# A change to a kernel

A Trainium2 kernel in raw Bass. Each change is traced through the code before it is run; then its result is given, and at the end why.

## The inputs

From the reference program:

~~~python
D_MODEL = 2048
BATCH = 1
SEQ = 256
DEPTH = 1
GRID_W = 64
CTX_LEN = 256
EPS = 1e-6
RWKV_HEADS = 16
RWKV_HEAD = 64
RWKV_DIM = RWKV_HEADS * RWKV_HEAD
DECAY_LORA = 96
AAA_LORA = 96
GATE_LORA = 256
N_DIR = 2
DECAY_SCALE = math.exp(-0.5)
LNX_EPS = 64e-5
MLA_HEADS = 16
Q_LORA = 512
KV_LORA = 512
QK_NOPE = 128
QK_ROPE = 64
V_HEAD = 128
ROPE_THETA = 10000.0
ATTN_SCALE = (QK_NOPE + QK_ROPE) ** -0.5
Q_BLOCK = 128
D_FF = 5632
CONV_W = 3
N_BRANCH = 2
RWKV_IN = 3 * RWKV_DIM + N_DIR * DECAY_LORA + N_DIR * AAA_LORA + GATE_LORA
MLA_IN = Q_LORA + KV_LORA + QK_ROPE
GATE_IN = N_BRANCH * D_MODEL
D_IN = RWKV_IN + MLA_IN + GATE_IN
RWKV_SPLITS = [RWKV_DIM, 2 * RWKV_DIM, 3 * RWKV_DIM,
               3 * RWKV_DIM + N_DIR * DECAY_LORA,
               3 * RWKV_DIM + N_DIR * (DECAY_LORA + AAA_LORA)]
DEPTH_2 = 2
D_POOL = D_MODEL // 2
D_ATTN = D_MODEL // 2
D_MIX = D_POOL + D_ATTN
POOL_WINDOWS = (2, 4, 8, 16)
N_POOL_GROUPS = len(POOL_WINDOWS)
O_POOL_V = 0
def setup_inputs(seed=0):
    out = dict(first_inputs(seed))
    for name, value in second_inputs(seed + 1).items():
        if name != "x":
            out[name + "_2"] = value
    return out
def setup_inputs(seed=0):
    import zlib
    import numpy as np
    out = dict(_drawn_inputs(seed))
    spreads = {}
    factors = {'norm_mix_pre': 4.66,
     'norm_mix_post': 8.0,
     'norm_ffn_pre': 6.715,
     'norm_ffn_post': 8.0,
     'rwkv_k_k': 46.211,
     'rwkv_k_a': 6.018,
     'rwkv_lnx_w': 38.494,
     'rwkv_lnx_b': 37.079,
     'mla_q_norm': 8.0,
     'mla_kv_norm': 8.0,
     'gate_b': 8.0,
     'ffn_conv_b': 8.0,
     'norm_w_2': 4.159,
     'pool_scale_2': 6.495,
     'q_norm_w_2': 8.0,
     'k_norm_w_2': 8.0,
     'lambda_q1_2': 3.711,
     'lambda_k1_2': 23.709,
     'lambda_k2_2': 7.969,
     'subln_w_2': 42.324}
    for name, (base, spread) in spreads.items():
        noise = np.random.default_rng([zlib.crc32(name.encode()), seed]).standard_normal(out[name].shape)
        drawn = base * np.exp(spread * noise) if base else spread * noise
        out[name] = __import__('jax').numpy.asarray(drawn.astype(out[name].dtype))
    for name, factor in factors.items():
        out[name] = (out[name] * factor).astype(out[name].dtype)
    return out
~~~

## The kernel

This version passes the check below. Parts that the changes do not touch are left out, as marked.

~~~python
from contextlib import ExitStack
import numpy as np
import concourse.bass as bass
from concourse import mybir
F32 = mybir.dt.float32
F32R = mybir.dt.float32r
ACT = mybir.ActivationFunctionType
ALU = mybir.AluOpType
AX = mybir.AxisListType
P = 128
D = 2048
DC = D // P
TOK = 256
T2 = 2 * TOK
N = 512
# ... lines 16 to 30 left out
LA = 3
ADA_RAW = 3
ADA_HEAD = 8
HALF = D // 2
PHASES = [("ckv", 1, 16, 4, 3), ("kpe", 1, 16, 1, 0), ("cq", 1, 16, 4, 3), ("mla", 8, 8, 7, 7),
          ("kv", 4, 16, 4, 3), ("r", 2, 16, 4, 3), ("lora", 1, 16, 4, 3), ("gl", 1, 16, 2, 1),
          ("rwkv", 8, 0, 0, 0), ("gate", 8, 16, 4, 3), ("rproj", 4, 8, 4, 3), ("mproj", 4, 16, 4, 3),
          ("wout", 4, 16, 4, 3), ("ffn0", 1, 32, 8, 6), ("ffn", 10, 48, 8, 18), ("ffn1", 1, 16, 0, 12)]
# ... lines 39 to 46 left out
        c, b, d = c + n * nc_, b + n * nb, d + n * nd
    return chunk, block, done
C0, B0, D1 = _bases()
# ... lines 50 to 56 stand in the diff
       ("conv_w0", 44), ("conv_w1", 44), ("conv_w2", 44), ("conv_b", 44), ("q_norm", 4), ("kv_norm", 4),
       ("mu", 30), ("b_ada_2", 96), ("norm_2", 32), ("pool_scale", 16), ("qn_2", 2), ("kn_2", 2),
       ("subln", 2), ("lambda", 8)]
# ... lines 60 to 64 left out
CONST = [("ident", 128), ("ones", 128), ("bones", 128), ("bmean", 128), ("sel", 8), ("eps", 2), ("one", 1),
# ... lines 66 to 98 left out
    put("eps", np.tile(np.array([[EPS, LNX_EPS]], np.float32), (P, 1)))
# ... lines 100 to 129 left out
def head_constants():
    c = np.zeros((P, HCOLS), np.float32)
    half, row = np.arange(P) // 64, np.arange(P) % 32
# ... lines 133 to 138 left out
def at(labels, label, it=0, base=0):
    return base + it * len(labels) + labels.index(label) + 1
# ... lines 141 to 147 left out
def build(nc, A, out):
    ctx = ExitStack()
    with ctx:
# ... lines 151 to 153 left out
        def sb(name, shape, kb, dt=F32):
            return nc.alloc_sbuf_tensor_at(name, shape, dt, offset=SBUF0 + int(kb * 1024))
        psum = ctx.enter_context(nc.psum_tensor("psum", [P, 8, 512], F32))
        PS = [psum[:, i, :] for i in range(8)]
# ... lines 158 to 175 left out
        D0 = 70
# ... lines 177 to 188 left out
        oT = sb("oT", [P, 16, TOK], D0 + 90)
# ... lines 190 to 209 left out
        cond_l = sb("cond_l", [P, 2, D], D0 + 121.75)
        junk_l = sb("junk_l", [P, 2, HALF], D0 + 113.75)
# ... lines 212 to 242 left out
        fin = sb("fin", [P, 2, TOK], D0 + 114)
# ... lines 244 to 246 left out
        yacc = sb("yacc", [P, TOK], D0 + 120)
# ... lines 248 to 255 left out
        y_all = sb("y_all", [P, 9, TOK], D0 + 128)
        g_rwkv = sb("g_rwkv", [P, DC, TOK], D0 + 0)
        g_mla = sb("g_mla", [P, DC, TOK], D0 + 32)
        yhi = sb("yhi", [P, 8, TOK], D0 + 64, F32R)
        ylo = sb("ylo", [P, 8, TOK], D0 + 72, F32R)
        ohi = sb("ohi", [P, DC, TOK], D0 + 16, F32R)
        olo = sb("olo", [P, DC, TOK], D0 + 48, F32R)
        mrg = sb("mrg", [P, DC, TOK], D0 + 105.75)
        mhi = sb("mhi", [P, DC, TOK], D0 + 0, F32R)
        mlo = sb("mlo", [P, DC, TOK], D0 + 32, F32R)
# ... lines 266 to 284 left out
        nsq6 = sb("nsq6", [P, 2, T2], D0 + 84)
        nrs6 = sb("nrs6", [P, T2], D0 + 80)
        mix = sb("mix", [P, DC, T2], D0 + 64)
# ... lines 288 to 293 stand in the diff
        sq2 = sb("sq2", [P, 4, T2], D0 + 120)
        rope2 = sb("rope2", [P, 2, TOK], D0 + 128)
        rs2 = sb("rs2", [P, T2], D0 + 130)
# ... lines 297 to 305 left out
        def C(name, a=0, b=None):
            w = dict(CONST)[name]
            return con[:, COFF[name] + a:COFF[name] + (w if b is None else b)]
        def H(name, rows=slice(0, P)):
# ... lines 310 to 314 left out
        ident, ones, bones, bmean, rot = C("ident"), C("ones"), C("bones"), C("bmean"), C("rot")
# ... lines 316 to 336 left out
        cond_in2 = sem("cond_in2")
# ... lines 338 to 366 left out
        rw_pe = sem("rw_pe")
        rw_act = sem("rw_act")
        rw_dve = sem("rw_dve")
        def scan_steps(*more):
            return [f"Z{d}{i}" for i in range(1, 7) for d in range(2)] + list(more)
        FIRST_PE = ["kn", "w0", "w1", "a0", "a1", "kx", "al0"]
        FIRST_ACT = ["sq", "kn", "nx", "w0", "w1", "a0", "a1", "E0", "E1", "dc"]
        FIRST_DVE = ["rc", "L0", "L1", "kd", "kk", "bt", "abk0", "abk1", "rs", "I0"]
        RW_PE = ["be0", "trv", "al1", "B01", "ta0", "B11", "X01", "Y01", "tb0", "X11", "Y11", "be1"]
# ... lines 376 to 380 left out
        RW_ACT = ["v", "ta0", "X01", "Y01", "tb0", "X11", "Y11", "sq", "X02", "Y02", "tk0", "X12", "Y12", "sd", "kn"]
        RW_ACT += ["ta1", "X03", "Y03", "w0", "X13", "Y13", "tb1", "w1", "a0", "nx", "X04", "Y04", "tk1", "X14", "Y14", "a1", "E0", "P10"]
        RW_ACT += ["P11", "Y05", "Y15", "gs", "E1", "WU0", "WU1", "yc", "dc"]
        RW_DVE = ["I1", "B01", "B11", "ar0", "B02", "B12", "ce", "ar1", "B03", "B13", "rc", "out", "L0", "B04", "B14", "L1", "kd"]
        RW_DVE += ["B05", "B15", "kk", "bv", "bt", "abk0", "W0", "W1", "abk1", "GH0", "Q", "GH1"] + scan_steps("I0", "rs")
        LAST_PE, LAST_ACT, LAST_DVE = ["mn", "vr"], ["sd"], ["ce", "out"]
        RW_END = len(FIRST_DVE) + 8 * len(RW_DVE) + len(LAST_DVE)
        SCAN = [[0, 1, 2, 3, 4, 5, 6, 7], [3, 2, 1, 0, 7, 6, 5, 4]]
        s_hi = sem("s_hi")
        s_lo = sem("s_lo")
        mg_done = sem("mg_done")
# ... lines 392 to 403 left out
        x2_in = sem("x2_in")
# ... lines 405 to 410 left out
        sg_done = sem("sg_done")
        at_pe = [sem(f"at_pe{l}") for l in range(2)]
        at_act = [sem(f"at_act{l}") for l in range(2)]
        at_dve = [sem(f"at_dve{l}") for l in range(2)]
# ... lines 415 to 425 left out
        AT_PE, AT_ACT, AT_DVE = [[], []], [[], []], [[], []]
# ... lines 427 to 463 left out
        def _(sp):
            def seg(view, c0, lc0, nch):
                for r in range(nch // 2):
                    lc = lc0 + 2 * r
                    src = view(r)
                    c = c0 + lc
                    if not isinstance(c, int) or c >= 2 * RAW:
                        sp.wait_ge(w_lo, c - 2 * RAW + 2)
                    slot = (lc // 2) % RAW
                    sp.dma_start(raw[:, slot, :, 0:src.shape[2]], src).then_inc(raw_in[slot], 16)
# ... lines 474 to 548 left out
        def _(pool):
            for i in range(4):
                pool.dma_start(xT[:, 4 * i:4 * i + 4, :], A["xT"][:, 4 * i:4 * i + 4, :]).then_inc(xT_in[i], 16)
            def reduce_in(n0, n1):
                for m in range(n0 // 2, n1 // 2):
                    if m >= 2:
                        pool.wait_ge(red_done, 2 * m - 2)
                    pool.dma_start(red_raw[m % 2][:, :], A["w_adaT"][m // 2 * P:m // 2 * P + P, m % 2 * HALF:m % 2 * HALF + HALF]).then_inc(red_in[m % 2], 16)
# ... lines 557 to 564 left out
            pool.dma_start(o_keep, oT[:, :, :]).then_inc(o_saved, 16)
# ... lines 566 to 593 left out
            pool.wait_ge(red_done, RED_EARLY)
# ... lines 595 to 612 left out
            def pair(it, snap, last):
# ... lines 614 to 617 left out
                pool.wait_ge(rw_dve, it * len(RW_DVE) + len(FIRST_DVE))
# ... lines 619 to 633 left out
                pool.wait_ge(rw_dve, at(RW_DVE, "bv", it, len(FIRST_DVE)))
# ... lines 635 to 644 left out
            pool.wait_ge(rw_dve, len(FIRST_DVE) + 8 * len(RW_DVE))
# ... lines 646 to 649 left out
            pool.wait_ge(rw_dve, RW_END)
            pool.dma_start(oT[:, :, :], o_keep).then_inc(o_in, 16)
            pool.wait_ge(ada_used, 8 * (ADA_HEAD + 24))
            reduce_in(RED_EARLY, RED_EARLY + 4)
# ... lines 654 to 665 stand in the diff
            pool.dma_start(hcon[:, :], A["hconsts"]).then_inc(hcon_in, 16)
            pool.wait_ge(hcon_in, 16)
            pool.wait_ge(crow_in, 16)
            for l in range(2):
# ... lines 670 to 678 left out
                pool.wait_ge(at_dve[l], 2 * len(AT_DVE[l]))
                pool.dma_start(xall[:, :, :], x2_keep).then_inc(x2_in, 16)
                pool.wait_ge(x2_in, 16 * l + 16)
        @block.tensor
        def _(pe):
# ... lines 684 to 702 left out
            def seg(c0, lc0, nch, b0, nblk, product, each=True, ready=None, between=None, parts=None):
                for k in range(nch):
                    slot = (lc0 + k) % HL
                    pe.wait_ge(w_lo, c0 + lc0 + k + 1)
                    if ready is not None:
                        pe.wait_ge(n_lo, ready + k + 1)
                    if parts and k % parts[1] == 0:
                        pe.wait_ge(s_lo, parts[0] + k // parts[1] + 1)
                    for m in range(nblk):
                        if k == 0 and callable(each):
                            each(m)
                        elif k == 0 and each:
                            pe.wait_ge(blk_free, b0 + m - 3)
                        pairs, dst, first = product(m, k, slot)
                        for i, (l, r) in enumerate(pairs):
                            mm = pe.matmul(dst, l, r, start=(k == 0 and i == 0 and first), stop=(k == nch - 1 and i == 2),
                                           skip_group_check=True)
                        if k == nch - 1 and m < nblk - 1:
                            mm.then_inc(blk_done, 1)
                    mm.then_inc(w_used, 1)
                    if between:
                        between(k)
            def rows(xhi, xlo, T, bank=0):
                def product(m, k, slot):
                    wh, wl = whi[:, slot, m * P:m * P + P], wlo[:, slot, m * P:m * P + P]
                    return [(wh, xhi(k)), (wh, xlo(k)), (wl, xhi(k))], PS[bank + m][:, 0:T], True
                return product
            h2 = rows(lambda k: hhi[:, :, k, :], lambda k: hlo[:, :, k, :], T2)
            h1 = rows(lambda k: hhi[:, 1, k, :], lambda k: hlo[:, 1, k, :], TOK)
            def total(n, j, of, src, bank=5, squares=None):
# ... lines 733 to 736 left out
                pe.matmul(PS[bank][:, 0:src.shape[-1]], ones, src, start=(j == 0), stop=(j == of - 1)).then_inc(n_mm, 1)
# ... lines 738 to 898 left out
            for it in range(8):
# ... lines 900 to 1095 left out
                for i in range(4, 8):
                    for d in range(2):
                        c = SCAN[d][i] - 4
# ... lines 1099 to 1110 stand in the diff
                for it in range(4):
                    seg(C0[name] + it * n, 0, n, B0[name] + it * 4, 4, x_, parts=(split, 4))
            def out_steps(g):
                for m in range(4):
                    total(WO, 4 * g + m, DC, nsqw[:, g % 2, m, :], 5, g + 1)
            for it in range(4):
                seg(C0["wout"] + it * 16, 0, 16, B0["wout"] + it * 4, 4, rows(lambda k: mhi[:, k, :], lambda k: mlo[:, k, :], TOK), parts=(6, 4),
                    between=lambda k: k == 12 and it > 0 and out_steps(it - 1))
# ... lines 1119 to 1121 left out
            f1 = rows(lambda k: fhi[:, k, :], lambda k: flo[:, k, :], TOK)
            f1_up = rows(lambda k: fhi[:, k, :], lambda k: flo[:, k, :], TOK, 4)
            ud = [rows(lambda k: uhi[:, k, :], lambda k: ulo[:, k, :], TOK, b) for b in (4, 0)]
# ... lines 1125 to 1132 left out
            for it in range(10):
                c, b = C0["ffn"] + it * 48, B0["ffn"] + it * 8
                seg(c, 0, 16, b, 4, f1, False, between=lambda k: k == 3 and pe.wait_ge(blk_free, b))
                down(c, 16, it, b)
                seg(c, 32, 16, b + 4, 4, f1_up, lambda m: pe.wait_ge(dn_free, it * 16 + 8 + m + 1),
                    between=lambda k: k == 3 and pe.wait_ge(dn_free, it * 16 + 16))
# ... lines 1139 to 1150 left out
            for l in range(2):
# ... lines 1152 to 1155 left out
                T = T2 if l == 0 else TOK
                t0 = T2 - T
# ... lines 1158 to 1181 left out
                def heads(it):
                    c, b0 = C0[f"qkv{'ab'[it]}{l}"], B0[f"qkv{'ab'[it]}{l}"]
                    def norms(k):
                        if k == 4:
# ... lines 1186 to 1188 left out
                            else:
                                pe.wait_ge(at_dve[l], len(AT_DVE[l]))
                        for b in {4: (0, 1, 2), 8: (3, 4, 5), 12: (6, 7)}.get(k, ()):
                            pe.wait_ge(blk_free, b0 + b + 1)
                            if b >= 3:
                                pe.wait_ge(at_dve[l], at(AT_DVE[l], f"t{b - 3}", it))
# ... lines 1195 to 1204 left out
                def attention(it, k):
                    def spread(i):
# ... lines 1207 to 1209 left out
                        if i >= 4:
                            pe.wait_ge(at_dve[l], at(AT_DVE[l], f"f{QK_HEADS[i - 4]}", it))
                        done(pe.matmul(PS[4 + i % 4][:, ts], H("spread_k" if b >= 4 else "spread_q", rows_), rs2[rows_, ts], start=True, stop=True,
                                       tile_position=(32 * (b % 4), 0)))
                    def scores(u):
                        h, t = units[u]
                        if u == 0:
                            pe.wait_ge(at_dve[l], at(AT_DVE[l], "f7", it))
# ... lines 1218 to 1224 left out
                    def turn(u):
                        pe.wait_ge(at_dve[l], at(AT_DVE[l], f"a{u}", it))
# ... lines 1227 to 1238 left out
                    if k in HEADS_AT[l]:
                        j = 4 * HEADS_AT[l].index(k)
                        pe.wait_ge(at_dve[l], at(AT_DVE[l], "rc", it))
# ... lines 1242 to 1249 left out
                    if k == SUMS_AT[l]:
                        pe.wait_ge(at_act[l], at(AT_ACT[l], "o3", it))
                        for h in range(4):
                            mm = pe.matmul(PS[4][32 * h:32 * h + 32, t0:T2], H("sum_o"), qk[:, h, t0:T2], start=True, stop=True, tile_position=(0, 32 * h))
                        done(mm)
                    if k == SPREAD_AT[l]:
                        pe.wait_ge(at_dve[l], at(AT_DVE[l], "rco", it))
                        for h in range(4):
                            rows_ = slice(32 * h, 32 * h + 32)
                            done(pe.matmul(PS[4 + h][:, t0:T2], H("spread_o", rows_), rs2[rows_, t0:T2], start=True, stop=True, tile_position=(32 * h, 0)))
                def gates(name, it):
                    for j in range(2):
                        seg(C0[f"{name}{l}"] + j * 16, 0, 16, B0[f"{name}{l}"] + j * 4, 4, hl, between=lambda k: attention(it, 16 * j + k))
                seg(C0[f"poolv{l}"], 0, 16, B0[f"poolv{l}"], 4, hl, ready=(2 + l) * DC + 8)
                seg(C0[f"poolv{l}"] + 16, 0, 16, B0[f"poolv{l}"] + 4, 4, hl, between=lambda k: pooled(0, k))
                heads(0)
                gates("poolg", 0)
# ... lines 1267 to 1273 stand in the diff
        def _(act):
            own = Own(act, act_own)
            def hi(c0, lcs, width=N):
                for lc in lcs:
                    c = c0 + lc
                    if lc % 2 == 0:
                        act.wait_ge(raw_in[(lc // 2) % RAW], 2 * c0 + 16 * (lc // 8 + 1))
                    if not isinstance(c, int) or c >= HL:
                        act.wait_ge(w_used, c - HL + 1)
                    act.activation(whi[:, lc % HL, 0:width], raw[:, (lc // 2) % RAW, lc % 2, 0:width], ACT.Copy).then_inc(w_hi, 1)
            def ada_take(g):
                act.wait_ge(ada_used, g * 8 + 8)
                act.activation(ada_sb[:, :], PS[4][:, 0:256], ACT.Copy).then_inc(ada_out, 1)
# ... lines 1287 to 1292 left out
            def square(n, j, src, dst):
                if j >= 2:
                    act.wait_ge(n_mm, M0[n] + j - 1)
                act.activation(dst, src, ACT.Square).then_inc(n_sq, 1)
            def root(n, dst, bank, width, steps=None):
                act.wait_ge(n_mm, M0[n + 1] if steps is None else M0[n] + steps)
                act.activation(dst, PS[bank][:, 0:dst.shape[-1]], ACT.Sqrt, bias=C("eps", 0, 1), scale=1.0 / width).then_inc(n_std, 1)
            def split(n, T, buf, dst):
                for k in range(n):
                    act.wait_ge(n_f32, nf[0] + 1)
                    act.activation(dst(k), like(buf[:, 1 + na[0] % 2, 0:T], dst(k)), ACT.Copy).then_inc(n_hi, 1)
                    na[0] += 1
                    nf[0] += 1
            def shifted_split(T, buf, shift, dst, after, width=N, then=None):
                for k in range(DC):
# ... lines 1308 to 1320 left out
                    act.activation(dst(k), like(f, dst(k)), ACT.Copy).then_inc(n_hi, 1)
# ... lines 1322 to 1346 left out
            for m in range(4):
                block_done(c + 16, D1["ckv"], m, 4)
                act.activation(ckv[:, m, :], PS[m][:, :], ACT.Copy).then_inc(blk_free, 1)
# ... lines 1350 to 1353 left out
            act.activation(kpe[:, :], PS[4][:, :], ACT.Copy).then_inc(blk_free, 1)
# ... lines 1355 to 1492 left out
            def first_done(ins, label):
                assert FIRST_ACT[first_n[0]] == label, label
                first_n[0] += 1
                ins.then_inc(rw_act, 1)
            fp = lambda n: act.wait_ge(rw_pe, at(FIRST_PE, n))
            fd = lambda n: act.wait_ge(rw_dve, at(FIRST_DVE, n))
# ... lines 1499 to 1506 left out
            for it in range(8):
                pe_at = lambda n: act.wait_ge(rw_pe, at(RW_PE, n, it, len(FIRST_PE)))
                dve_at = lambda n: act.wait_ge(rw_dve, at(RW_DVE, n, it, len(FIRST_DVE)))
# ... lines 1510 to 1512 left out
                def done(ins, label):
                    assert RW_ACT[step[0]] == label, (RW_ACT[step[0]], label)
                    step[0] += 1
                    ins.then_inc(rw_act, 1)
# ... lines 1517 to 1574 left out
                done(act.activation(gsb[:, :], PS[5][:, 0:TOK], ACT.Copy), "gs")
                decays(done, 1, dve_at)
                solved(0)
                solved(1)
                ada_take(it * 3 + ADA_HEAD + 2)
                pe_at("YZ")
# ... lines 1581 to 1620 stand in the diff
                    block_done(c + 16, D1["wout"] + it * 3, m, 4)
                    act.activation(wo[:, 4 * it + m, :], PS[m][:, 0:TOK], ACT.Copy).then_inc(blk_free, 1)
            out_squares(3)
# ... lines 1624 to 1629 left out
            def gate_out(c_end, d0):
                for m in range(4):
                    block_done(c_end, d0, m, 4)
                    act.activation(gpad[:, m, 1:TOK + 1], PS[m][:, 0:TOK], ACT.Copy).then_inc(blk_free, 1)
            def gelu(g, c):
                hi(c, range(16 + LA, 20 + LA))
                for m in range(4):
                    act.wait_ge(cv_done, g * 4 + m + 1)
                    act.activation(ge[:, m, :], ge[:, m, :], ACT.Gelu_apprx_tanh, bias=Vd("conv_b", g * 4 + m)).then_inc(ge_done, 1)
                    hi(c, range(20 + 2 * m + LA, 22 + 2 * m + LA))
            def u_split(b):
                for m in range(4):
                    act.wait_ge(blk_free, b + m + 1)
                    act.activation(uhi[:, m, :], ge[:, m, :], ACT.Copy).then_inc(u_hi, 1)
# ... lines 1644 to 1685 left out
            for l in range(2):
# ... lines 1687 to 1691 left out
                T = T2 if l == 0 else TOK
                t0 = T2 - T
# ... lines 1694 to 1696 left out
                for it in range(2):
                    c = C0[f"poolv{l}"] + it * 16
                    hi(c, range(LA if it else LA + 14, 16 + LA))
                    for m in range(4):
# ... lines 1701 to 1703 left out
                        if l == 0:
                            act.activation(xp[:, m, :, 16:16 + TOK], PS[m][:, :].rearrange("p (s t) -> p s t", t=TOK), ACT.Copy).then_inc(blk_free, 1)
                        else:
                            act.activation(xp[:, m, 1, 16:16 + TOK], PS[m][:, 0:TOK], ACT.Copy).then_inc(blk_free, 1)
                def done(ins):
                    ins.then_inc(at_act[l], 1)
                def heads(it):
# ... lines 1711 to 1718 left out
                    for i in range(3):
# ... lines 1720 to 1723 left out
                        else:
                            if l:
                                act.wait_ge(at_dve[l], at(AT_DVE[l], "z", it))
# ... lines 1727 to 1735 left out
                        for m in range(4):
                            block_done(c + 16 * i + 16, d0 + 3 * i, m, 4)
                            ts = slice(t0 if i == 0 else 0, T2)
                            dst = qk[:, 4 * i + m, ts] if i < 2 else v2[:, m, :]
                            act.activation(dst, PS[m][:, 0:dst.shape[1]], ACT.Copy).then_inc(blk_free, 1)
# ... lines 1741 to 1743 left out
                def attention(it, k):
# ... lines 1745 to 1750 left out
                    for u in units_at(l, k, 2):
                        nk = 2 if units[u][1] < 2 else 4
                        act.wait_ge(at_pe[l], at(AT_PE[l], f"T{u}", it))
                        done(act.activation(aTs[:, u % 2, 0:nk, :], PS[6][:, 0:nk * P].rearrange("p (k q) -> p k q", q=P), ACT.Copy))
                    for u in units_at(l, k, 0):
                        nk = TOK if units[u][1] < 2 else T2
                        act.wait_ge(at_dve[l], at(AT_DVE[l], f"mx{u}", it))
# ... lines 1758 to 1760 left out
                        act.activation(pr[:, i, 0, 0:nk], PS[4][:, 0:nk], ACT.Exp, bias=smx2[:, s + 2:s + 3], scale=DIFF_SCALE,
                                       accum_out=smx2[:, s + 4:s + 5])
                        done(act.activation(pr[:, i, 1, 0:nk], PS[5][:, 0:nk], ACT.Exp, bias=smx2[:, s + 3:s + 4], scale=DIFF_SCALE,
                                            accum_out=smx2[:, s + 5:s + 6]))
                    if k == SUMS_AT[l]:
                        act.wait_ge(at_pe[l], at(AT_PE[l], "no", it))
                        done(act.activation(rs2[:, t0:T2], PS[4][:, t0:T2], ACT.Sqrt, bias=C("eps", 0, 1), scale=1.0 / P))
                def gates(name, it):
                    for k in range(32):
# ... lines 1770 to 1775 stand in the diff
                            if n >= 4:
                                act.wait_ge(sg_done, n - 3)
                            act.activation(stmp[:, m, 0:T], PS[m][:, 0:T], ACT.Silu).then_inc(blk_free, 1)
                        attention(it, k)
                heads(0)
# ... lines 1781 to 1800 stand in the diff
        def _(dve):
            own = Own(dve, dve_own)
            def lo(c0, lcs, width=N):
                for lc in lcs:
                    dve.wait_ge(w_hi, c0 + lc + 1)
                    dve.tensor_tensor(wlo[:, lc % HL, 0:width], raw[:, (lc // 2) % RAW, lc % 2, 0:width],
                                      whi[:, lc % HL, 0:width].bitcast(F32), ALU.subtract).then_inc(w_lo, 1)
# ... lines 1808 to 1816 left out
            def ada_bias(g, mod, bias, n):
                dve.wait_ge(ada_fin, g + 1)
                dve.tensor_tensor(mod[:, bass.ds(n, 4), :], PS[4][:, 256:264].rearrange("p (m j) -> p m j", j=2),
                                  Vd(bias, n, 4).unsqueeze(2).to_broadcast([P, 4, 2]), ALU.add).then_inc(mod_ready, 1)
# ... lines 1821 to 1829 left out
            def rest(T, buf, dst, upto_):
                while rest.n < upto_:
# ... lines 1832 to 1834 left out
                    dve.tensor_tensor(d[0], like(buf[:, d[2], 0:T], d[0]), d[1].bitcast(F32), ALU.subtract).then_inc(n_lo, 1)
                    rest.n += 1
            rest.n, rest.dst = 0, {}
            def modulated(T, src, buf, rs, hi_of, lo_of, after, width=N, first=None):
                for k in range(DC):
# ... lines 1840 to 1846 left out
                    dve.tensor_tensor(buf[:, i % 2, 0:T], src(k), rs[:, 0:T], ALU.mult).then_inc(n_tt, 1)
# ... lines 1848 to 1853 left out
            def gained(n, T, src, buf, rs, g, hi_of, lo_of):
                for k in range(n):
# ... lines 1856 to 1860 left out
                    dve.scalar_tensor_tensor(buf[:, 1 + i % 2, 0:T], src(k), g(k), rs[:, 0:T], ALU.mult, ALU.mult).then_inc(n_f32, 1)
# ... lines 1862 to 1953 left out
            def shift(m, mu, n, dst, latents=False):
                s = slice(1, 2) if latents else slice(0, 2)
                dve.wait_ge(blk_free, n[0])
                src = pad[:, m, s, :]
# ... lines 1958 to 1962 left out
            def lo_reduced(c, cond, junk, n, skip=0, width=N, after=N):
                for i in range(skip, 16):
                    lo(c, (LA + i,), after if LA + i >= 16 else width)
                    for _ in range((i - skip + 1) * n // (16 - skip) - (i - skip) * n // (16 - skip)):
                        reduced(lo_reduced.n, cond, junk)
                        lo_reduced.n += 1
# ... lines 1969 to 2101 left out
            for it in range(8):
                step = [0]
                pe_at = lambda n: dve.wait_ge(rw_pe, at(RW_PE, n, it, len(FIRST_PE)))
                act_at = lambda n: dve.wait_ge(rw_act, at(RW_ACT, n, it, len(FIRST_ACT)))
                def done(ins, label):
                    assert RW_DVE[step[0]] == label, (RW_DVE[step[0]], label)
                    step[0] += 1
                    ins.then_inc(rw_dve, 1)
                    dve.wait_ge(rw_dve, at(RW_DVE, label, it, len(FIRST_DVE)))
# ... lines 2111 to 2183 left out
                    else:
                        inverse_step(own.then if i < 6 else lambda ins: done(ins, "I0"), 0, i - 2)
                scaled_r(done)
# ... lines 2187 to 2218 stand in the diff
                    TT(mrg[:, n, :], PS[m][:, 0:TOK].unsqueeze(1), g_rwkv[:, n, :], ALU.mult).then_inc(blk_free, 1)
# ... lines 2220 to 2226 stand in the diff
                    TT(g_mla[:, n, :], PS[m][:, 0:TOK].unsqueeze(1), g_mla[:, n, :], ALU.mult).then_inc(blk_free, 1)
                    dve.wait_ge(blk_free, B0["mproj"] + it * 4 + m + 1)
                    t = TT(mrg[:, n, :], mrg[:, n, :], g_mla[:, n, :], ALU.add)
# ... lines 2230 to 2239 stand in the diff
                rs = nrs3
                norm_scale(n, nrs3[:, :])
                if ready:
                    ready()
                for k in range(DC):
                    if k % 4 == 0:
                        own.then(TT(src[:, k:k + 4, :], src[:, k:k + 4, :], rs[:, 0:TOK].unsqueeze(1).to_broadcast([P, 4, TOK]), ALU.mult))
                    STT(dst(k), src[:, k, :], cf[:, k:k + 1], x1[:, k, :], ALU.mult, ALU.add).then_inc(x1_done, 1)
# ... lines 2248 to 2264 left out
            def gated(c_end, d0, g):
# ... lines 2266 to 2269 left out
                for m in range(4):
                    dve.wait_ge(u_hi, g * 4 + m + 1)
                    TT(ulo[:, m, :], ge[:, m, :], uhi[:, m, :].bitcast(F32), ALU.subtract).then_inc(u_lo, 1)
# ... lines 2273 to 2306 left out
            dve.wait_ge(red_done, RED_ALL)
            for l in range(2):
# ... lines 2309 to 2323 left out
                T = T2 if l == 0 else TOK
                t0 = T2 - T
# ... lines 2326 to 2348 left out
                def pooled(it, g):
                    dve.wait_ge(pw_mm, 4 * l + it * 2 + g + 1)
                    for j in range(2):
                        k = it * 4 + g * 2 + j
                        TS(mix[:, k, t0:T2], PS[5 + j][:, 0:T], V("pool_scale", 8 * l + k), None, ALU.mult).then_inc(pm_done, 1)
# ... lines 2354 to 2358 left out
                def done(ins, label, it):
                    ins.then_inc(at_dve[l], 1)
                    dve.wait_ge(at_dve[l], at(AT_DVE[l], label, it))
# ... lines 2362 to 2396 left out
                def attention(it, k):
# ... lines 2398 to 2422 left out
                    if k == SUMS_AT[l] + 1:
                        dve.wait_ge(at_act[l], at(AT_ACT[l], "rto", it))
                        done(dve.reciprocal(rs2[:, t0:T2], rs2[:, t0:T2]), "rco", it)
                    if k == SPREAD_AT[l]:
                        for h in range(4):
                            n = it * 4 + 8 + h
                            dve.wait_ge(at_pe[l], at(AT_PE[l], f"co{h}", it))
                            done(STT(mix[:, n, t0:T2], mix[:, n, t0:T2], sub2[:, l:l + 1], PS[4 + h][:, t0:T2], ALU.mult, ALU.mult), f"fo{h}", it)
                def gates(name, it):
                    def gated(j):
                        for m in range(4):
                            dve.wait_ge(blk_free, B0[f"{name}{l}"] + j * 4 + m + 1)
                            n = it * 8 + j * 4 + m
                            TT(mix[:, n, t0:T2], mix[:, n, t0:T2], stmp[:, m, 0:T], ALU.mult).then_inc(sg_done, 1)
                    for k in range(32):
                        lo(C0[f"{name}{l}"] + 16 * (k // 16), (LA + k % 16,))
# ... lines 2439 to 2444 stand in the diff
                    lo(C0[f"poolv{l}"] + 16, (LA + i,))
                    pool_steps(0, i)
                heads(0)
                dve.wait_ge(pm_done, 8 * l + 8)
                gates("poolg", 0)
# ... lines 2450 to 2465 stand in the diff
                        gate = lambda j: mod2[:, bass.ds(it * 4 + 48 * l + 32 + m, 1), j:j + 1].rearrange("p a b -> p (a b)")
                        if l == 0:
                            own.then(STT(xall[:, n, 0:TOK], PS[m][:, 0:TOK].unsqueeze(1), gate(1), xall[:, n, 0:TOK], ALU.mult, ALU.add))
                        STT(xall[:, n, TOK:T2], PS[m][:, T - TOK:T].unsqueeze(1), gate(0), xall[:, n, TOK:T2], ALU.mult, ALU.add).then_inc(blk_free, 1)
# ... lines 2470 to 2529 left out
~~~

## The check

Each version is built for the chip and then run in the instruction-level simulator with its race detector on. The run must end, and the outputs must be finite and agree with the reference within bounds. A version can fail by a data race, a semaphore race, a deadlock, NaN or inf, wrong values, a read of memory that it has not written, or a refusal by the build. The simulator fills memory that was never written with NaN and refuses most reads of bytes that still belong to an earlier tile.

## Change 1, to the kernel above

~~~diff
--- before.py
+++ after.py
@@ -50,7 +50,7 @@
 RED_FIRST = 8
 RED_KV0, RED_KV, RED_R, RED_GL, RED_GATE, RED_WOUT = 0, 16, 6, 8, 6, 8
 RED_EARLY = RED_KV0 + 3 * RED_KV + 2 * RED_R + RED_KV + RED_GL
-RED_MID = RED_EARLY + 8 * RED_GATE + 4 * RED_WOUT
+RED_MID = RED_EARLY + 7 * RED_GATE + 4 * RED_WOUT
 RED_ALL = 256
 RED_FFN = [10 if i < RED_ALL - RED_MID - 90 else 9 for i in range(10)]
 VEC = [("b_ada", 96), ("mix_pre", 16), ("mix_post", 16), ("ffn_pre", 16), ("ffn_post", 16), ("gate_b", 32),
@@ -288,6 +288,8 @@
         mixhi = sb("mixhi", [P, DC, T2], D0 + 0, F32R)
         mixlo = sb("mixlo", [P, DC, T2], D0 + 32, F32R)
         qk = sb("qk", [P, 8, T2], D0 + 96)
+        mixhi0 = sb("mixhi0", [P, 2, T2], D0 + 96, F32R)
+        mixlo0 = sb("mixlo0", [P, 2, T2], D0 + 100, F32R)
         v2 = sb("v2", [P, 4, N], D0 + 112)
         pr = sb("pr", [P, 3, 2, T2], D0 + 120)
         aTs = sb("aTs", [P, 2, 4, P], D0 + 132)
@@ -654,12 +656,12 @@
             pool.wait_ge(s_lo, 2)
             pool.dma_start(cond_l[:, :, :], cond_keep).then_inc(cond_in2, 16)
             pool.wait_ge(o_in, 16)
-            reduce_in(RED_EARLY + 4, RED_EARLY + 8 * RED_GATE + 4)
+            reduce_in(RED_EARLY + 4, RED_EARLY + 7 * RED_GATE + 4)
             pool.wait_ge(cond_in2, 16)
             pool.wait_ge(s_lo, 2 + 4)
             pool.dma_start(x1[:, :, :], A["xT"][:, :, TOK:T2]).then_inc(x1_in, 16)
             pool.wait_ge(x1_in, 16)
-            reduce_in(RED_EARLY + 8 * RED_GATE + 4, RED_ALL)
+            reduce_in(RED_EARLY + 7 * RED_GATE + 4, RED_ALL)
             pool.wait_ge(u_lo, 44)
             pool.wait_ge(red_done, RED_ALL)
             pool.dma_start(xall[:, :, 0:TOK], A["ctx_2T"]).then_inc(crow_in, 16)
@@ -1099,12 +1101,21 @@
                         for h in range(2):
                             mm = pe.matmul(PS[2 + c % 2][HS[h], ch(c // 2)], state(d, i)[HS[h], :], qt[d][HS[h], ch(c)], start=False, stop=(i == 7 and d == 1), skip_group_check=True)
                 done(mm, "YZ")
-            pe.wait_ge(rw_act, 8 * len(RW_ACT) + len(FIRST_ACT))
-            pe.matmul(PS[7][:, 0:TOK], bmean, yacc[:, :], start=True, stop=True).then_inc(rw_pe, 1)
-            pe.wait_ge(rw_dve, at(LAST_DVE, "ce", 0, 8 * len(RW_DVE) + len(FIRST_DVE)))
-            pe.matmul(PS[7][:, 0:TOK], bmean, fin[:, 1, :], start=True, stop=True).then_inc(rw_pe, 1)
-            pe.wait_ge(rw_dve, RW_END)
-            for it in range(8):
+            RW_ACT_END, RW_DVE_END = 8 * len(RW_ACT) + len(FIRST_ACT), 8 * len(RW_DVE) + len(FIRST_DVE)
+            def gate_free(m):
+                if m == 0:
+                    pe.wait_ge(rw_dve, RW_DVE_END)
+                if m == 2:
+                    pe.wait_ge(rw_act, RW_ACT_END)
+            def last_norm(k):
+                if k == 0:
+                    pe.wait_ge(rw_act, RW_ACT_END)
+                    pe.matmul(PS[7][:, 0:TOK], bmean, yacc[:, :], start=True, stop=True).then_inc(rw_pe, 1)
+                if k == 2:
+                    pe.wait_ge(rw_dve, at(LAST_DVE, "ce", 0, RW_DVE_END))
+                    pe.matmul(PS[7][:, 0:TOK], bmean, fin[:, 1, :], start=True, stop=True).then_inc(rw_pe, 1)
+            seg(C0["gate"], 0, 16, B0["gate"], 4, h1, each=gate_free, between=last_norm)
+            for it in range(1, 8):
                 seg(C0["gate"] + it * 16, 0, 16, B0["gate"] + it * 4, 4, h1)
             for name, n, xh, xl, split in (("rproj", 8, yhi, ylo, 0), ("mproj", 16, ohi, olo, 2)):
                 x_ = rows(lambda k: xh[:, k, :], lambda k: xl[:, k, :], TOK)
@@ -1267,7 +1278,7 @@
                 heads(1)
                 gates("attng", 1)
                 pe.wait_ge(at_dve[l], 2 * len(AT_DVE[l]))
-                xm = rows(lambda k: mixhi[:, k, t0:T2], lambda k: mixlo[:, k, t0:T2], T)
+                xm = rows(lambda k: (mixhi0 if k < 2 else mixhi)[:, k, t0:T2], lambda k: (mixlo0 if k < 2 else mixlo)[:, k, t0:T2], T)
                 for it in range(4):
                     seg(C0[f"out{l}"] + it * 16, 0, 16, B0[f"out{l}"] + it * 4, 4, xm, parts=(10 + 8 * l, 2))
         @block.scalar
@@ -1581,40 +1592,52 @@
                 done(act.activation(yacc[:, :].rearrange("p (b e c) -> p b e c", e=2, c=CH), psum[:, 2:4, 0:P].rearrange("p e (b c) -> p b e c", c=CH), ACT.Copy), "yc")
                 dve_at("Z16")
                 chunk_decays(done)
-            act.wait_ge(rw_pe, at(LAST_PE, "vr", 0, 8 * len(RW_PE) + len(FIRST_PE)))
-            act.activation(yacc[:, :], PS[7][:, 0:TOK], ACT.Sqrt, bias=C("eps", 1, 2)).then_inc(rw_act, 1)
-            def split_hi(src, dst, ready=None, n=4):
-                for g in range(src.shape[1] // n):
-                    if ready:
-                        ready(g)
-                    act.activation(dst[:, n * g:n * g + n, :], src[:, n * g:n * g + n, :], ACT.Copy).then_inc(s_hi, 1)
-            act.wait_ge(rw_dve, RW_END)
-            split_hi(y_all[:, 1:9, :], yhi)
+            def split_hi(src, dst, g, n=4):
+                act.activation(dst[:, n * g:n * g + n, :], src[:, n * g:n * g + n, :], ACT.Copy).then_inc(s_hi, 1)
             for half, dst in enumerate((g_rwkv, g_mla)):
                 for it in range(4):
                     c, d0 = C0["gate"] + half * 64 + it * 16, D1["gate"] + half * 12 + it * 3
-                    hi(c, range(LA, 16 + LA))
+                    if half == 0 and it == 0:
+                        hi(c, (3, 4, 5))
+                        act.wait_ge(rw_pe, at(LAST_PE, "vr", 0, 8 * len(RW_PE) + len(FIRST_PE)))
+                        act.activation(yacc[:, :], PS[7][:, 0:TOK], ACT.Sqrt, bias=C("eps", 1, 2)).then_inc(rw_act, 1)
+                        hi(c, range(6, 10))
+                        act.wait_ge(rw_dve, RW_END)
+                        for g in range(2):
+                            split_hi(y_all[:, 1:9, :], yhi, g)
+                        hi(c, range(10, 16 + LA))
+                    else:
+                        hi(c, range(LA, 16 + LA))
                     for m in range(4):
                         block_done(c + 16, d0, m, 4)
                         act.activation(dst[:, bass.ds(it * 4 + m, 1), :], PS[m][:, 0:TOK].unsqueeze(1), ACT.Sigmoid,
                                        bias=Vd("gate_b", it * 4 + 16 * half + m)).then_inc(blk_free, 1)
             act.wait_ge(w_used, C0["rproj"])
             act.wait_ge(o_in, 16)
-            split_hi(oT, ohi)
-            for name, n in (("rproj", 8), ("mproj", 16)):
-                for it in range(4):
-                    hi(C0[name] + it * n, range(LA, n + LA))
-            split_hi(mrg, mhi, lambda g: act.wait_ge(mg_done, g + 1 if g < 3 else 4))
+            for it in range(4):
+                hi(C0["rproj"] + it * 8, range(LA, 8 + LA))
+                split_hi(oT, ohi, (it + 3) % 4)
+            for it in range(4):
+                hi(C0["mproj"] + it * 16, range(LA, 8))
+                if it:
+                    act.wait_ge(mg_done, it)
+                    split_hi(mrg, mhi, it - 1)
+                hi(C0["mproj"] + it * 16, range(8, 16 + LA))
             def out_squares(g):
                 act.wait_ge(blk_free, B0["wout"] + 4 * g + 4)
                 if g >= 2:
                     act.wait_ge(n_mm, M0[WO] + 4 * g - 4)
                 act.activation(nsqw[:, g % 2, :, :], wo[:, 4 * g:4 * g + 4, :], ACT.Square).then_inc(n_sq, 1)
-            act.wait_ge(s_lo, 2 + 4 + 4)
             for it in range(4):
                 c = C0["wout"] + it * 16
-                hi(c, range(LA, 8))
-                if it:
+                if it == 0:
+                    hi(c, range(LA, 6))
+                    act.wait_ge(mg_done, 4)
+                    split_hi(mrg, mhi, 3)
+                    hi(c, range(6, 8))
+                    act.wait_ge(s_lo, 2 + 4 + 4)
+                else:
+                    hi(c, range(LA, 8))
                     out_squares(it - 1)
                 hi(c, range(8, 16 + LA))
                 for m in range(4):
@@ -1770,6 +1793,9 @@
                         j = k // 16
                         c = C0[f"{name}{l}"] + 16 * j
                         hi(c, (LA + k % 16,))
+                        if it == 1 and k == 31:
+                            act.wait_ge(at_dve[l], 2 * len(AT_DVE[l]))
+                            act.activation(mixhi0[:, :, t0:T2], mix[:, 0:2, t0:T2], ACT.Copy).then_inc(s_hi, 1)
                         for m in range(4 if k % 16 == 15 else 0):
                             n = 16 * l + 8 * it + 4 * j + m
                             block_done(c + 16, D1[f"{name}{l}"] + 3 * j, m, 4)
@@ -1781,20 +1807,24 @@
                 gates("poolg", 0)
                 heads(1)
                 gates("attng", 1)
-                act.wait_ge(at_dve[l], 2 * len(AT_DVE[l]))
                 act.wait_ge(w_used, C0[f"out{l}"])
-                split_hi(mix[:, :, t0:T2], mixhi[:, :, t0:T2], lambda g: act.wait_ge(sg_done, 16 * l + 16), 2)
+                for i in range(16):
+                    if i % 2 == 0 and i < 14:
+                        if i == 10:
+                            act.wait_ge(sg_done, 16 * l + 16)
+                        split_hi(mix[:, :, t0:T2], mixhi[:, :, t0:T2], i // 2 + 1, 2)
+                    hi(C0[f"out{l}"], (LA + i,))
                 if l == 0:
                     act.wait_ge(s_lo, 18)
-                    for it in range(4):
+                    for it in range(1, 4):
                         for i in range(16):
                             hi(C0["out0"] + it * 16, (LA + i,))
-                            if it and i in (3, 6, 9, 12):
+                            if i in (3, 6, 9, 12):
                                 out_square(4 * it - 5 + i // 3)
                     for q in range(12, 16):
                         out_square(q)
                 else:
-                    for it in range(3):
+                    for it in range(1, 3):
                         hi(C0["out1"] + it * 16, range(LA, 16 + LA))
             hi(C0["out1"] + 48, range(LA, 16))
         @block.vector
@@ -2187,32 +2217,34 @@
                 ada(2)
             last_done = lambda ins, label: (ins.then_inc(rw_dve, 1), dve.wait_ge(rw_dve, at(LAST_DVE, label, 0, 8 * len(RW_DVE) + len(FIRST_DVE))))
             centred(last_done, lambda n: dve.wait_ge(rw_pe, at(LAST_PE, n, 0, 8 * len(RW_PE) + len(FIRST_PE))))
+            lo(C0["gate"], (3, 4, 5))
             dve.wait_ge(rw_in2, 8 * 32 + 16)
             normed(last_done, lambda n: dve.wait_ge(rw_act, at(LAST_ACT, n, 0, 8 * len(RW_ACT) + len(FIRST_ACT))), 8)
             TT, TS, STT = dve.tensor_tensor, dve.tensor_scalar, dve.scalar_tensor_tensor
             ns = [0]
-            def split_lo(src, hi_, lo_, n=4):
-                for g in range(src.shape[1] // n):
-                    s = slice(n * g, n * g + n)
-                    ns[0] += 1
-                    dve.wait_ge(s_hi, ns[0])
-                    TT(lo_[:, s, :], src[:, s, :], hi_[:, s, :].bitcast(F32), ALU.subtract).then_inc(s_lo, 1)
+            def split_lo(src, hi_, lo_, g, n=4):
+                s = slice(n * g, n * g + n)
+                ns[0] += 1
+                dve.wait_ge(s_hi, ns[0])
+                TT(lo_[:, s, :], src[:, s, :], hi_[:, s, :].bitcast(F32), ALU.subtract).then_inc(s_lo, 1)
             def block_done(c_end, d0, m, nblk):
                 if m < nblk - 1:
                     dve.wait_ge(blk_done, d0 + m + 1)
                 else:
                     dve.wait_ge(w_used, c_end)
-            split_lo(y_all[:, 1:9, :], yhi, ylo)
-            for it in range(8):
-                if it == 0:
-                    lo(C0["gate"], range(LA, LA + RED_FIRST))
-                    dve.wait_ge(cond_in2, 16)
-                lo_reduced(C0["gate"] + it * 16, cond_l, junk_l, RED_GATE, RED_FIRST if it == 0 else 0)
-            split_lo(oT, ohi, olo)
+            lo(C0["gate"], range(6, 10))
+            for g in range(2):
+                split_lo(y_all[:, 1:9, :], yhi, ylo, g)
+            lo(C0["gate"], range(10, 16 + LA))
+            dve.wait_ge(cond_in2, 16)
+            for it in range(1, 8):
+                lo_reduced(C0["gate"] + it * 16, cond_l, junk_l, RED_GATE)
             dve.wait_ge(blk_free, B0["rproj"])
             for it in range(4):
                 c = C0["rproj"] + it * 8
                 lo(c, range(LA, 8 + LA))
+                split_lo(oT, ohi, olo, (it + 3) % 4)
+                dve.wait_ge(s_lo, ns[0])
                 for m in range(4):
                     block_done(c + 8, D1["rproj"] + it * 3, m, 4)
                     n = bass.ds(it * 4 + m, 1)
@@ -2220,7 +2252,10 @@
             dve.wait_ge(blk_free, B0["mproj"])
             for it in range(4):
                 c = C0["mproj"] + it * 16
-                lo(c, range(LA, 16 + LA))
+                lo(c, range(LA, 8))
+                if it:
+                    split_lo(mrg, mhi, mlo, it - 1)
+                lo(c, range(8, 16 + LA))
                 for m in range(4):
                     block_done(c + 16, D1["mproj"] + it * 3, m, 4)
                     n = bass.ds(it * 4 + m, 1)
@@ -2230,10 +2265,11 @@
                     if m < 3:
                         own.then(t)
                 t.then_inc(mg_done, 1)
-            split_lo(mrg, mhi, mlo)
+            lo(C0["wout"], (3, 4, 5))
+            split_lo(mrg, mhi, mlo, 3)
             dve.wait_ge(s_lo, ns[0])
             for it in range(4):
-                lo_reduced(C0["wout"] + it * 16, cond_l, junk_l, RED_WOUT)
+                lo_reduced(C0["wout"] + it * 16, cond_l, junk_l, RED_WOUT, 0 if it else 3)
             assert lo_reduced.n == RED_MID
             def residual(n, dst, src, g0, post, ready):
                 own.then(TT(cf[:, :], mod1[:, g0:g0 + 16, 0], V(post, 0, 16), ALU.mult))
@@ -2439,6 +2475,10 @@
                         attention(it, k)
                         if k == 17:
                             gated(0)
+                        if it == 1 and k == 31:
+                            ns[0] += 1
+                            dve.wait_ge(s_hi, ns[0])
+                            TT(mixlo0[:, :, t0:T2], mix[:, 0:2, t0:T2], mixhi0[:, :, t0:T2].bitcast(F32), ALU.subtract).then_inc(s_lo, 1)
                     gated(1)
                 lo(C0[f"poolv{l}"], range(LA + 14, 16 + LA))
                 for i in range(16):
@@ -2450,16 +2490,18 @@
                 heads(1)
                 gates("attng", 1)
                 dve.wait_ge(sg_done, 16 * l + 16)
-                split_lo(mix[:, :, t0:T2], mixhi[:, :, t0:T2], mixlo[:, :, t0:T2], 2)
-                dve.wait_ge(x2_in, 16 * l + 16)
                 def out_add(it, ahead):
                     c = C0[f"out{l}"] + it * 16
                     for i in range(13 + ahead):
+                        if it == 0 and i % 2 == 0 and i < 14:
+                            split_lo(mix[:, :, t0:T2], mixhi[:, :, t0:T2], mixlo[:, :, t0:T2], i // 2 + 1, 2)
                         lo(c, (LA + i,))
                         if l == 0 and it and i in (4, 7, 10, 13):
                             q = 4 * it - 5 + (i - 1) // 3
                             if q:
                                 add_square(X3, q, nsq6, nacc6[:, :])
+                    if it == 0:
+                        dve.wait_ge(x2_in, 16 * l + 16)
                     for m in range(4):
                         block_done(c + 16, D1[f"out{l}"] + it * 3, m, 4)
                         n = bass.ds(it * 4 + m, 1)
~~~

### Trace

1. The hunks in order.
 - `RED_MID` and both `reduce_in` bounds use 7 instead of 8 gate trips.
 - New `mixhi0` (D0+96, 2*512*4 = 4 KiB) and `mixlo0` (D0+100) alias `qk`.
 - Tensor: gate trip 0 runs `gate_free` and `last_norm`; the final norm matmuls move inside it (banks 0-3 and 7; rw_act, rw_dve, rw_pe).
 - `xm` takes chunks 0 and 1 from the new names.
 - Scalar: `split_hi` does one group per call, spread over gate, rproj, mproj, wout and out; one copy into `mixhi0` at it 1, k 31.
 - Vector: the matching `split_lo` calls, `lo` reordering, `x2_in` wait moved.

2. Reduction counts. RED_EARLY = 48+12+16+8 = 84; RED_MID = 84+42+32 = 158. RED_FFN has 98-90 = 8 tens and two nines, 98 in all, which reaches 256. Pool's first call ends at 130, m = 64, needing `red_done` 126 = 84+42, which gate trips 1..7 supply. The rest follows `x1_in`, whose gate is `s_lo` 6, reached in rproj without further reductions. In wout trip 0, skip 3 spreads 8 reductions over 13 steps and the floor sum still ends at 8. The assert and the queue agree.

3. Does gate trip 0 deadlock? Chunks 0..2 are split beforehand. Tensor does chunk 0, then `mn` after RW_ACT_END; chunks 1 and 2; then `vr` after "ce". Scalar does `hi(c, (3, 4, 5))` before waiting for `vr`. HL's value is left out; with four slots, lc 5 needs chunk 1 used, which precedes `vr`. Vector finishes `centred`, which needs only `mn`, before `lo(..., (3, 4, 5))`. Scalar's "sd" then feeds `normed`, which reaches RW_END. Scalar's hi 6..9 needs at most chunk 5 used, and chunks 3..5 have their `lo`. Next come the y splits: Scalar's `s_hi` needs RW_END, and Vector's wait for it follows lo 6..9. No circle appears.

4. PSUM in that trip. Blocks 0..3 write banks 0..3. `gate_free(0)` waits for all eight trips' Vector steps; `gate_free(2)` waits for RW_ACT_END, which covers "yc" reading `psum[:, 2:4, ...]`. Could a Scalar read of banks 0 or 1 be outstanding at m = 0 or 1? Scalar waits for "Z16" after "yc"; the Vector end comes after Z16, and the printed list puts WU0 and WU1 before "yc". Only "dc" can be later, and its body is left out. The norm matmuls use bank 7 with their own start, so by the Trainium skill's PSUM page their flag clearing stays in bank 7 and leaves the open groups intact. `vr` overwrites bank 7 only after "ce". The dropped `blk_free` waits concern the gl blocks, long before the recurrence.

5. Memory in the same trip. `fin` (114..116) and `yacc` (120..121) lie in `junk_l` (113.75..121.75), and `y_all` in `cond_l`. Trip 0 no longer reduces, so `junk_l` is first written in trip 1, after RW_END and `cond_in2`. RW_END follows "sd", which follows `vr`'s read of `fin`. That closes.

6. oT groups go out as 3, 0, 1, 2. `oT` spans 90..106 and `mrg` starts at 105.75, so `mrg[:, 0]` shares 256 bytes with `oT[:, 15]`. Group 3 is split in trip 0, and `dve.wait_ge(s_lo, ns[0])` precedes the first `mrg` product, so both reads are over. But mproj keeps `parts=(2, 4)`: k = 0 waits for s_lo 3, which group 3 meets. Can tensor read group 0 early? It also waits for w_lo of mproj chunk 0, produced by Vector in rproj trip 3, after Vector itself waited for s_lo 3, 4 and 5 (groups 3, 0, 1). Chunk 3 comes from mproj's own `lo`, after the s_lo 6 wait. Group 2 is needed at k = 8. The w_lo chain orders every read.

7. mrg splits inside mproj. `mhi` (0..16) covers `g_rwkv`, fully consumed in rproj before any `mg_done`. `mlo` (32..48) covers `g_mla` channel for channel; group it-1 is written after trip it-1's adds, and later channels stay untouched. `ohi` (16..32) and `olo` (48..64) are disjoint from both. Scalar waits for `mg_done` it after hi 3..7; Vector's drain of trip it-1 precedes its lo 3..7 and split, so no circle. wout needs s_lo 7..10 for groups 0..3 in order. Group 3 is split after hi 3..5 on both engines; `junk_l` writes over `mrg` follow the s_lo 10 wait. `wo` writes follow Scalar's wait for 10.

8. `mixhi0` and its source. At k = 31 Scalar waits for `2 * len(AT_DVE[l])`. Vector's last steps (`fo`) need tensor's spread, which follows tensor's `sum_o` reads of `qk`, so `qk` is dead. Could that wait block the attention itself? Scalar's sums precede SPREAD_AT, since "rco" stands between, and hi for k = 31 is already issued. Tensor can finish chunk 31 and the spread; Vector reaches its `s_hi` wait only after `attention(it, 31)`. The source `mix[:, 0:2]` was multiplied in poolg; Scalar's Silu at n = 16l+11 has waited for sg_done 16l+8. Written before read, with F32R outputs and the same t0:T2 range that tensor reads.

9. Remaining out splits. Scalar's i = 0, 2, 4, 6, 8 copy groups 1..5, mix 2..11, with no new wait. Silu at n = 16l+15 waited for sg_done 16l+12, which covers them. Group 6 (mix 12, 13) is at i = 10, where `act.wait_ge(sg_done, 16 * l + 16)` stands; group 7 is at i = 12. s_hi and s_lo still grow by 8 per layer (1+7), so `parts=(10 + 8 * l, 2)` and `s_lo` 18 hold. Tensor at chunk i needs group i//2, while group i//2+1 is issued before hi LA+i. `nsq6` (84..88), inside `mix`, is squared into only after s_lo 18.

10. `xall`. Pool reloads it from `x2_keep` once `at_dve[l]` is full, the same event that releases the `mixhi0` copy. Does `xall` cover 96..104? Its allocation line is left out. It takes 32 KiB; the attention scratch spans 96..136, 40 KiB, so it could leave exactly these 8 KiB free or cover them. No printed line gives an overlap. The moved `x2_in` wait still precedes the first `xall` access in `out_add`.

11. Weighing. Counts, aliases and part waits close on printed lines. The riskiest new access is the `mixhi0`/`mixlo0` write over `qk`: its former readers are closed by `act.wait_ge(at_dve[l], 2 * len(AT_DVE[l]))`, while its distance from the reload of `xall` rests on an unprinted offset. If that overlapped, a data race would show first. The forecast is a pass.

Verdict before the run: it passes the check (chance of passing: 69 in 100).

### Result

The version passed the check. It also gave the right result on a Trainium2 chip.

## Why change 1 passed

A near version read memory that it had not written, or went out of bounds:

~~~text
RuntimeError: Attempt to read data for sbuf tensor oT_82 (id: 39) accessed memory that's potentially conflicting with
  - mrg_184 (line 155, 
~~~

From that version to this one:

~~~diff
--- before.py
+++ after.py
@@ -1617,5 +1617,5 @@
             for it in range(4):
                 hi(C0["rproj"] + it * 8, range(LA, 8 + LA))
-                split_hi(oT, ohi, it)
+                split_hi(oT, ohi, (it + 3) % 4)
             for it in range(4):
                 hi(C0["mproj"] + it * 16, range(LA, 8))
@@ -2244,5 +2244,6 @@
                 c = C0["rproj"] + it * 8
                 lo(c, range(LA, 8 + LA))
-                split_lo(oT, ohi, olo, it)
+                split_lo(oT, ohi, olo, (it + 3) % 4)
+                dve.wait_ge(s_lo, ns[0])
                 for m in range(4):
                     block_done(c + 8, D1["rproj"] + it * 3, m, 4)
~~~

The tightest place is a 256-byte overlap. `oT` starts at D0+90 and takes 16 KiB, so it ends at D0+106, while `mrg` starts at D0+105.75. The start of `mrg[:, 0]` therefore lies on the end of `oT[:, 15]`, and rproj's first product, in trip 0, writes it.

The kernel before the change issued every `oT` split ahead of the rproj loop. The change spreads the splits over the four trips, so group 3 (channels 12 to 15) must go first. `(it + 3) % 4` gives the order 3, 0, 1, 2. In trip 0 Vector's split waits for Scalar's `s_hi`, so Scalar's read is over. `dve.wait_ge(s_lo, ns[0])`, here at 3, then holds the `mrg` product until Vector's own read has finished.

The near version split group `it` in trip `it`, so group 3 was read in trip 3, after `mrg[:, 0]` had been written. Its message, as far as it is printed, names `oT` and `mrg`; the engine whose read stopped, likely Scalar's `split_hi`, is not named. The rule that refuses a read of bytes now holding another tensor comes from the check and the message.

The new order still feeds mproj, because Vector's `w_lo` increments for its first chunks come after its waits for groups 3, 0 and 1, and chunk 3's after group 2.

The trace in hindsight. Step 6 decided it: it found the 256 bytes, the order 3, 0, 1, 2 and the `s_lo` wait; the near run confirms the overlap and the need for the order. Step 11 nevertheless called the `mixhi0`/`mixlo0` write the riskiest access.

Step 4 is false in "the dropped `blk_free` waits concern the gl blocks": the waits are for b0-3 to b0, four blocks, and gl has two, so the other two are lora's. Both phases precede the recurrence, so the closing stands.

Step 3 assumed four slots, as HL is left out. Step 4's order for banks 0 and 1 does not follow either: a Scalar wait for "Z16" after "yc" places no Scalar read before the Vector end, so that WU0 and WU1 are over by then is not shown on printed lines. Step 4 left "dc" open and step 10 left `xall`'s offset open; the passing run showed no fault from either in the simulator.

To carry over. When a block of reads is spread over loop trips that write another buffer, compare the two buffers' byte ranges and check that the part sharing bytes is read, and its reads waited for, before the first write to those bytes.
